# A change to a kernel

A Trainium2 kernel in Tile. Each change is traced through the code before it is run; then its result is given, and at the end why.

## The inputs

From the reference program:

~~~python
D_MODEL = 1024
BATCH = 1
SEQ = 2048
DEPTH = 1
D_MIX = D_MODEL
HEAD_DIM = 64
W_A = D_MIX // 4
W_B = D_MIX // 4
W_C = D_MIX - W_A - W_B
N_HEADS_A = W_A // HEAD_DIM
N_Q_HEADS = W_C // HEAD_DIM
GQA_GROUP = 4
N_KV_HEADS = N_Q_HEADS // GQA_GROUP
KV_W = N_KV_HEADS * HEAD_DIM
CHUNK = 128
CONV_WIDTH = 31
CONV_PAD = CONV_WIDTH // 2
WINDOW = 128
BLOCK = 128
N_BUCKETS = 32
MAX_DISTANCE = 128
LN_EPS = 1e-5
NEG_INF = -1e30
DEEPNORM_ALPHA = (2 * DEPTH) ** 0.25
DEEPNORM_BETA = (8 * DEPTH) ** -0.25
SPLITS = (W_A, W_A, W_A,
          W_B, W_B, W_B,
          W_C, KV_W, KV_W, W_C)
D_IN = 3 * W_A + 3 * W_B + 2 * W_C + 2 * KV_W
ATTN_WIDTH = 3 * D_MODEL // 4
N_ATTN_HEADS = ATTN_WIDTH // HEAD_DIM
CONV_WIDTH_2 = D_MODEL - ATTN_WIDTH
MIX_WIDTH = ATTN_WIDTH + CONV_WIDTH_2
IN_WIDTH = 4 * ATTN_WIDTH + 4 * CONV_WIDTH_2
CONV_K = 3
DILATED_PATTERNS = ((128, 1), (512, 4), (2048, 16))
ROPE_THETA = 10000.0
NORM_EPS = 1e-6
_drawn_inputs = setup_inputs
def setup_inputs(seed=0):
    out = dict(first_inputs(seed))
    for name, value in second_inputs(seed + 1).items():
        if name != "x":
            out[name + "_2"] = value
    return out
def setup_inputs(seed=0):
    import zlib
    import numpy as np
    out = dict(_drawn_inputs(seed))
    spreads = {}
    factors = {'gmlp_ln_g': 7.308,
     'gmlp_ln_b': 8.0,
     'b_spatial': 3.601,
     'conv_b': 8.0,
     'conv_ln_g': 6.17,
     'conv_ln_b': 8.0,
     'attn_sink': 64.0,
     'rel_bias': 3.238,
     'norm_pre_g_2': 3.735,
     'norm_post_g_2': 46.444}
    for name, (base, spread) in spreads.items():
        noise = np.random.default_rng([zlib.crc32(name.encode()), seed]).standard_normal(out[name].shape)
        drawn = base * np.exp(spread * noise) if base else spread * noise
        out[name] = __import__('jax').numpy.asarray(drawn.astype(out[name].dtype))
    for name, factor in factors.items():
        out[name] = (out[name] * factor).astype(out[name].dtype)
    return out
~~~

## The kernel

This version passes the check below. Parts that the changes do not touch are left out, as marked.

~~~python
import math
from contextlib import ExitStack
import numpy as np
import concourse.bass as bass
import concourse.tile as tile
from concourse import mybir
from concourse._compat import with_exitstack
from concourse.masks import make_identity
F = mybir.dt.float32
R = mybir.dt.float32r
AF = mybir.ActivationFunctionType
OP = mybir.AluOpType
AX = mybir.AxisListType
S = 2048
D = 1024
NEG = -1e30
ALPHA = 2.0 ** 0.25
GELU_C = math.sqrt(2.0 / math.pi)
@with_exitstack
def tile_hybrid(
    ctx: ExitStack,
    tc: tile.TileContext,
# ... lines 23 to 27 left out
):
# ... lines 29 to 33 left out
    P = ctx.enter_context(tc.tile_pool(name="sb", bufs=1))
    dram = ctx.enter_context(tc.tile_pool(name="dram", bufs=1, space=bass.MemoryType.DRAM))
    psum = ctx.enter_context(tc.tile_pool(name="psum", bufs=1, space=bass.MemoryType.PSUM))
    BANKS = {"A": 3, "B": 2, "C": 2, "D": 1}
    def bank(tag):
        return psum.tile([128, 512], F, tag=tag, name="ps" + tag, bufs=BANKS[tag])
    def big(name, ty=F):
        return P.tile([128, 4096], ty, tag="big", name=name, bufs=10)
    def t2(name, ty=F):
        return P.tile([128, 512], ty, tag="t2", name=name, bufs=7)
    def wt(tag, ty, bufs):
        return P.tile([128, 8, 128], ty, tag=tag, name=tag, bufs=bufs)
    def small(name, shape, bufs=1):
        return P.tile(shape, F, tag=name, name=name, bufs=bufs)
    def dma(dst, src):
        nc.sync.dma_start(dst, src)
    def col(ap, n, name):
        t = small(name, [128, n])
        dma(t, ap.rearrange("(e p) -> p e", p=128))
        return t
    def row(dst, ap):
        n = dst.shape[-1]
        dma(dst, bass.AP(tensor=ap.tensor, offset=ap.offset, ap=[[0, dst.shape[0]], [1, n]]))
    def sub_lo(eng, dst, src, hi):
        eng.tensor_tensor(dst, src, hi.bitcast(F), op=OP.subtract)
    def copy(dst, src, **kw):
        nc.scalar.activation(dst, src, AF.Copy, **kw)
    def transpose4(pt, src):
        for t in range(4):
            nc.tensor.transpose(pt[:, t * 128:t * 128 + 128], src(t), ident)
    ident = small("ident", [128, 128])
    make_identity(nc, ident)
    mhalf = small("mhalf", [128, 4])
    nc.vector.memset(mhalf, -0.5)
    def rsqrt(dst, v, tmp):
        n = v.shape[1]
        nc.gpsimd.tensor_tensor(dst, v, mhalf[:, :n], op=OP.pow)
        nc.vector.tensor_tensor(tmp, dst, dst, op=OP.mult)
        nc.vector.scalar_tensor_tensor(tmp, tmp, -0.5, v, op0=OP.mult, op1=OP.mult)
        nc.vector.scalar_tensor_tensor(dst, tmp, 1.5, dst, op0=OP.add, op1=OP.mult)
    def dt(name, shape):
        return dram.tile(shape, F, name=name)
    d_qhi, d_qlo = dt("d_qhi", [512, S]), dt("d_qlo", [512, S])
    d_khi, d_klo = dt("d_khi", [128, S]), dt("d_klo", [128, S])
    d_v1 = dt("d_v1", [16, 128, 256])
    d_gu = dt("d_gu", [256, S])
    d_sp, d_yb, d_bg = dt("d_sp", [256, S]), dt("d_yb", [256, S]), dt("d_bg", [256, S])
    d_cg = dt("d_cg", [512, S])
    d_x1 = dt("d_x1", [S, D])
    d_q2hi, d_q2lo = dt("d_q2hi", [768, S]), dt("d_q2lo", [768, S])
    d_k2hi, d_k2lo = dt("d_k2hi", [768, S]), dt("d_k2lo", [768, S])
    d_v2 = dt("d_v2", [S, 12, 128])
    d_g2, d_cv2, d_o2 = dt("d_g2", [768, S]), dt("d_cv2", [256, S]), dt("d_o2", [768, S])
    d_bias = dt("d_bias", [128, 4096])
    rstd_s = small("rstd_s", [128, 16])
    nmr_s = small("nmr_s", [128, 16])
    def split_weights(ap):
        raw, hi, lo = wt("wraw", F, 1), wt("whi", R, 3), wt("wlo", R, 3)
        dma(raw, ap.rearrange("(k p) c -> p k c", p=128))
        copy(hi, raw)
        sub_lo(nc.gpsimd, lo, raw, hi)
        return hi, lo
    def group(w, cols, rhs, by_chunk=False):
        n = len(cols)
        if by_chunk:
            wps = [split_weights(w[:, c0:c0 + 128]) for c0 in cols]
        for i in range(4 * n):
            c, e = divmod(i, n) if by_chunk else (i % 4, i // 4)
            if not by_chunk and c == 0:
                wp = split_weights(w[:, cols[e]:cols[e] + 128])
            hi, lo = wps[e] if by_chunk else wp
            xh, xl = rhs[c]
            ps = bank("A")
            for k in range(8):
                nc.tensor.matmul(ps, hi[:, k], xh[:, k], start=k == 0, stop=False)
                nc.tensor.matmul(ps, hi[:, k], xl[:, k], start=False, stop=False)
                nc.tensor.matmul(ps, lo[:, k], xh[:, k], start=False, stop=k == 7)
            yield c, e, slice(c * 512, c * 512 + 512), ps
    def silu2(dst, ps):
        t = t2("t")
        nc.scalar.activation(t, ps, AF.Tanh, scale=0.5)
        nc.vector.scalar_tensor_tensor(dst if dst is not None else t, t, 1.0, ps, op0=OP.add, op1=OP.mult)
        return t
    def gelu2(dst, ps):
        u = t2("u")
        nc.scalar.activation(u, ps, AF.Square)
        nc.vector.tensor_scalar(u, u, 0.044715, 1.0, op0=OP.mult, op1=OP.add)
        nc.vector.tensor_tensor(u, u, ps, op=OP.mult)
        nc.scalar.activation(u, u, AF.Tanh, scale=GELU_C)
        nc.vector.scalar_tensor_tensor(dst, u, 1.0, ps, op0=OP.add, op1=OP.mult)
    def token_norm(tag, chunk, eps, btag):
        st, mv = small(tag + "st", [128, 4, 6], 2), small(tag + "mv", [128, 4, 2], 2)
        ve, tmp, rs = small(tag + "ve", [128, 4], 2), small(tag + "vt", [128, 4], 2), small(tag + "rs", [128, 4], 2)
        pts = []
        for hf in range(2):
            pt = bank(btag)
            for t in range(2):
                for e in range(2):
                    tt = hf * 2 + t
                    nc.tensor.transpose(pt[:, t * 256 + e * 128:t * 256 + e * 128 + 128], chunk[:, e, tt * 128:tt * 128 + 128], ident)
            for t in range(2):
                nc.vector.bn_stats(st[:, hf * 2 + t], pt[:, t * 256:t * 256 + 256])
                nc.vector.bn_aggr(mv[:, hf * 2 + t], st[:, hf * 2 + t])
            pts.append(pt)
        nc.vector.tensor_scalar(ve, mv[:, :, 1], eps, None, op0=OP.add)
        rsqrt(rs, ve, tmp)
        def normed(dst, t):
            nc.vector.tensor_scalar(dst, pts[t // 2][:, (t % 2) * 256:(t % 2) * 256 + 256], mv[:, t, 0:1], rs[:, t:t + 1], op0=OP.subtract, op1=OP.mult)
        return normed
    XT, XC = [], []
    def load_x(c):
        xc = big("xc").rearrange("p (t d) -> p t d", t=4)
        for t in range(4):
            dma(xc[:, t], x[c * 512 + t * 128:c * 512 + t * 128 + 128])
        XC.append(xc)
    load_x(0)
    g_in, b_in = col(ln_in_g, 8, "g_in"), col(ln_in_b, 8, "b_in")
    load_x(1)
    first = group(w_in, (1280, 1408, 2304), XT, True)
    def first_gates():
        for _ in range(3):
            c, e, cs, ps = next(first)
            t = silu2(None, ps)
            dma(d_bg[e * 128:e * 128 + 128, cs] if e < 2 else d_cg[0:128, cs], t)
    for c in range(4):
        xc = XC[c]
# ... lines 160 to 162 left out
        for t in range(4):
            for hf in range(2):
                nc.vector.bn_stats(st[:, t, hf], xc[:, t, hf * 512:hf * 512 + 512])
            nc.vector.bn_aggr(mv[:, t], st[:, t].rearrange("p a b -> p (a b)"))
        nc.vector.tensor_scalar(ve, mv[:, :, 1], 1e-5, None, op0=OP.add)
        rsqrt(rstd_s[:, cs], ve, tmp)
        nc.vector.scalar_tensor_tensor(nmr_s[:, cs], mv[:, :, 0], -1.0, rstd_s[:, cs], op0=OP.mult, op1=OP.mult)
        for t in range(4):
            i = c * 4 + t
            if t % 2:
                nc.vector.tensor_scalar(xc[:, t], xc[:, t], mv[:, t, 0:1], rstd_s[:, i:i + 1], op0=OP.subtract, op1=OP.mult)
            else:
                nc.scalar.activation(xc[:, t], xc[:, t], AF.Identity, bias=nmr_s[:, i:i + 1], scale=rstd_s[:, i:i + 1])
        xh, xl = (big(q, R).rearrange("p (k t) -> p k t", k=8) for q in ("xh", "xl"))
        for d in range(8):
            pt = bank("B")
            transpose4(pt, lambda t: xc[:, t, d * 128:d * 128 + 128])
            u = t2("u")
            nc.vector.tensor_scalar(u, pt, g_in[:, d:d + 1], b_in[:, d:d + 1], op0=OP.mult, op1=OP.add)
            nc.scalar.activation(xh[:, d], pt, AF.Identity, bias=b_in[:, d:d + 1], scale=g_in[:, d:d + 1])
            sub_lo(nc.gpsimd, xl[:, d], u, xh[:, d])
        XT.append((xh, xl))
        if c < 2:
# ... lines 186 to 189 left out
    def glu(e, cs, ps):
        t = t2("t")
        nc.scalar.activation(t, ps, AF.Tanh, scale=0.5)
        nc.vector.scalar_tensor_tensor(y2[:, e, cs], t, 1.0, y2[:, e, cs], op0=OP.add, op1=OP.mult)
    y2 = big("y2").rearrange("p (e t) -> p e t", e=2)
    for c, e, cs, ps in group(w_in, (768, 1024, 896, 1152), XT):
        if e % 2 == 0:
            copy(y2[:, e // 2, cs], ps)
        else:
            glu(e // 2, cs, ps)
    sc = big("scr")
# ... lines 201 to 207 left out
    dma(cw_raw, conv_w[0])
    pt = bank("C")
    for e in range(2):
        nc.tensor.transpose(pt[:, e * 32:e * 32 + 31], cw_raw[:, e * 128:e * 128 + 128], ident[:31, :31])
    nc.vector.tensor_scalar(cwt, pt[:, 0:64].rearrange("p (e k) -> p e k", e=2)[:, :, 0:31], 0.5, None, op0=OP.mult)
    cb, clg, clb = col(conv_b[0], 2, "cb"), col(conv_ln_g[0], 2, "clg"), col(conv_ln_b[0], 2, "clb")
    clg2, clb2 = small("clg2", [128, 2]), small("clb2", [128, 2])
    nc.vector.tensor_scalar(clg2, clg, 0.5, None, op0=OP.mult)
    nc.vector.tensor_scalar(clb2, clb, 0.5, None, op0=OP.mult)
    def conv_steps():
        for c in range(4):
            cs = slice(c * 512, c * 512 + 512)
            for e in range(2):
                nc.vector.tensor_scalar(acc[:, e], y2[:, e, cs], cwt[:, e, 15:16], cb[:, e:e + 1], op0=OP.mult, op1=OP.add)
                for k in range(31):
                    if k == 15:
                        continue
                    a = max(0, 15 - k - c * 512)
                    z = min(512, S + 15 - k - c * 512)
# ... lines 227 to 235 left out
            for e in range(2):
                pt = bank("C")
                transpose4(pt, lambda t: yn[:, t, e * 128:e * 128 + 128])
                es = slice(e * 128, e * 128 + 128)
                cth, cu, bgt = t2("cth"), t2("cu"), t2("bgt")
                dma(bgt, d_bg[es, cs])
                nc.scalar.activation(cth, pt, AF.Tanh, bias=clb2[:, e:e + 1], scale=clg2[:, e:e + 1])
# ... lines 243 to 248 left out
    def behind(units, each=1):
        for u in units:
            yield u
            for _ in range(each):
                next(conv, None)
    for q in range(2):
        for c, e, cs, ps in behind(group(w_in, (q * 128, 512 + q * 128), XT, True), 2):
# ... lines 256 to 267 left out
    pt = bank("B")
# ... lines 269 to 272 left out
    pt = bank("D")
# ... lines 274 to 277 left out
    def put_q(rows, cs, ps):
        hi, lo = t2("qh", R), t2("ql", R)
        copy(hi, ps, scale=0.125)
        nc.vector.scalar_tensor_tensor(lo, ps, 0.125, hi.bitcast(F), op0=OP.mult, op1=OP.subtract)
        dma(d_qhi[rows, cs], hi.bitcast(F))
        dma(d_qlo[rows, cs], lo.bitcast(F))
# ... lines 284 to 342 left out
    def last_gates(n):
        for _ in range(n):
            c, e, cs, ps = next(last)
            t = silu2(None, ps)
            dma(d_cg[128 + e * 128:256 + e * 128, cs], t)
# ... lines 348 to 352 left out
    def split_wout(dst, raw, w, hf):
        raw = raw.rearrange("p (k c) -> p k c", k=8)
        hi, lo = (big(q, R).rearrange("p (k c) -> p k c", k=8) for q in ("woh", "wol"))
        src = w[:, hf * 512:hf * 512 + 512].rearrange("(k p) c -> p k c", p=128)
        for j in range(4):
            js = slice(2 * j, 2 * j + 2)
            dma(raw[:, js], src[:, js])
            copy(hi[:, js], raw[:, js])
            sub_lo(nc.vector if j % 2 else nc.gpsimd, lo[:, js], raw[:, js], hi[:, js])
        dst[0].append(hi)
        dst[1].append(lo)
    def out_proj(hf, mh, ml, wo, tag):
        ps = bank(tag)
        hi, lo = wo[0][hf], wo[1][hf]
        for k in range(8):
            nc.tensor.matmul(ps, mh[:, k], hi[:, k], start=k == 0, stop=False)
            nc.tensor.matmul(ps, mh[:, k], lo[:, k], start=False, stop=False)
            nc.tensor.matmul(ps, ml[:, k], hi[:, k], start=False, stop=k == 7)
        return ps
    T = [big("arena%d" % i) for i in range(6)]
    bias = T[0][:, 0:3072].rearrange("p (h k) -> p h k", h=8)
    ag, ab, pg, pb = T[0][:, 3072:4096], T[1][:, 3072:4096], T[5][:, 2048:3072], T[5][:, 3072:4096]
    XR = [T[5][:, 0:1024], T[5][:, 1024:2048], T[2][:, 3072:4096]]
    dma(bias, bass.AP(tensor=d_bias.tensor, offset=d_bias.offset + 127, ap=[[4095, 128], [512, 8], [1, 384]]))
    sink = small("sink", [128, 8])
    row(sink, attn_sink[0])
    def band(b):
        k0, k1 = max(b - 1, 0), min(b + 1, 15)
        return k0, k1 - k0 + 1
    def attn_load(b):
# ... lines 383 to 385 left out
        A = T[3 + b % 2]
        Y = A[:, 0:1024].rearrange("p (h t) -> p h t", h=8)
        XX = A[:, 1024:1792].rearrange("p (v t) -> p v t", v=2)
        KL = A[:, 1792:2176]
# ... lines 390 to 397 left out
    def val_load(b):
        k0, nk = band(b)
        bsl = slice(b * 128, b * 128 + 128)
        A = T[3 + b % 2]
        V = A[:, 2176:2944].rearrange("p (t d) -> p t d", t=3)
        cg, sy = A[:, 2944:3456], A[:, 3456:3968].rearrange("p (e t) -> p e t", e=4)
        dma(V[:, :nk], d_v1[k0:k0 + nk].rearrange("t p d -> p t d"))
        dma(cg.rearrange("p (e t) -> p e t", e=4), d_cg[:, bsl].rearrange("(e p) t -> p e t", p=128))
        dma(sy[:, 0:2], d_sp[:, bsl].rearrange("(e p) t -> p e t", p=128))
        dma(sy[:, 2:4], d_yb[:, bsl].rearrange("(e p) t -> p e t", p=128))
        return V.bitcast(R), cg, sy
    def scores1(b, loaded):
        k0, nk = band(b)
        n, ko = nk * 128, (k0 - (b - 1)) * 128
        Y, XX, KL = loaded
        s = T[1 + b % 2][:, 0:3072].rearrange("p (h k) -> p h k", h=8)
        m, dn, es = small("m", [128, 8], 2), small("dn", [128, 8], 2), small("es", [128, 8], 2)
        for h in range(8):
            kv = h // 4
            hr = slice(kv * 64, kv * 64 + 64)
            ps = bank("A")
            nc.tensor.matmul(ps[:, :n], Y[:, h], XX[:, kv, :n], start=True, stop=False)
            nc.tensor.matmul(ps[:, :n], Y[hr, h], KL[hr, :n], start=False, stop=True)
            nc.vector.tensor_tensor_reduce(
                out=s[:, h, :n], in0=ps[:, :n], in1=bias[:, h, ko:ko + n], scale=1.0, scalar=-3e38,
                op0=OP.add, op1=OP.max, accum_out=m[:, h:h + 1])
        for q in range(2):
            g = slice(4 * q, 4 * q + 4)
            nc.vector.tensor_tensor(m[:, g], m[:, g], sink[:, g], op=OP.max)
            nc.vector.tensor_tensor(es[:, g], sink[:, g], m[:, g], op=OP.subtract)
            nc.vector.tensor_scalar(m[:, g], m[:, g], -1.0, None, op0=OP.mult)
            for h in range(4 * q, 4 * q + 4):
                nc.scalar.activation(s[:, h, :n], s[:, h, :n], AF.Exp, bias=m[:, h:h + 1], accum_out=dn[:, h:h + 1])
# ... lines 431 to 436 left out
    def values1(b, s, loaded):
        k0, nk = band(b)
        V, cg, sy = loaded
        mh, ml = wt("whi", R, 3), wt("wlo", R, 3)
        mix = t2("mix")
        for kv in range(2):
            po = bank("D")
            for kt in range(nk):
                pt = bank("B")
                transpose4(pt, lambda g: s[:, 4 * kv + g, kt * 128:kt * 128 + 128])
                th, tl = t2("pTh", R), t2("pTl", R)
                copy(th, pt)
                sub_lo(nc.vector, tl, pt, th)
                vv = V[:, kt, kv * 128:kv * 128 + 128]
                nc.tensor.matmul(po, vv, th, start=kt == 0, stop=False)
                nc.tensor.matmul(po, vv, tl, start=False, stop=kt == nk - 1)
            ot = t2("ot")[0:64].rearrange("p (a b t) -> p a b t", a=2, b=2)
            p4 = po.rearrange("p (a b t) -> p a b t", a=2, b=2)
            copy(ot, p4[64:128])
            for pr in range(2):
                nc.vector.tensor_tensor(mix[pr * 64:pr * 64 + 64, kv * 256:kv * 256 + 256].rearrange("p (a t) -> p a t", a=2), p4[0:64, :, pr], ot[:, :, pr], op=OP.add)
        nc.vector.tensor_tensor(mix, mix, cg, op=OP.mult)
        for q, sc_, src in ((0, 0.25, sy), (1, 0.5, mix.rearrange("p (e t) -> p e t", e=4))):
            qs = slice(4 * q, 4 * q + 4)
            copy(mh[:, qs], src, scale=sc_)
            nc.vector.scalar_tensor_tensor(ml[:, qs], src, sc_, mh[:, qs].bitcast(F), op0=OP.mult, op1=OP.subtract)
        return mh, ml
    def output1(b, mixed):
# ... lines 465 to 472 left out
        nc.vector.bn_aggr(mv, st.rearrange("p a b -> p (a b)"))
        nc.vector.tensor_scalar(sm[:, 0:1], mv[:, 1:2], 1e-5, None, op0=OP.add)
        rsqrt(sm[:, 1:2], sm[:, 0:1], sm[:, 2:3])
        nc.vector.tensor_scalar(xr, xr, mv[:, 0:1], sm[:, 1:2], op0=OP.subtract, op1=OP.mult)
# ... lines 477 to 479 left out
    def residual(b):
        xr = XR[b % 3]
        dma(xr, x[b * 128:b * 128 + 128])
        nc.scalar.activation(xr, xr, AF.Identity, bias=nmr_s[:, b:b + 1], scale=rstd_s[:, b:b + 1])
        nc.gpsimd.tensor_tensor(xr, xr, ag, op=OP.mult)
        nc.gpsimd.tensor_tensor(xr, xr, ab, op=OP.add)
# ... lines 486 to 496 left out
    row(pb, post_ln_b[0])
    nc.vector.tensor_scalar(ag, ag, ALPHA, None, op0=OP.mult)
    nc.vector.tensor_scalar(ab, ab, ALPHA, None, op0=OP.mult)
    def r4(t):
        return t.rearrange("p (r i) -> p r i", r=4)
    def at(t, rs, w):
        return t[rs].rearrange("p (r i) -> p r i", r=4)[:, :, 128 * w:128 * w + 128]
    g2 = col(norm_pre_g_2, 8, "g2")
    HT = []
    def norm2(w):
        xc = big("xc2").rearrange("p (r d) -> p r d", r=4)
        src = d_x1[w * 512:w * 512 + 512].rearrange("(p r) d -> p r d", r=4)
        for r in range(4):
            dma(xc[:, r], src[:, r])
        hh, hl = (big(q, R).rearrange("p (k t) -> p k t", k=8) for q in ("hh", "hl"))
        ms, mq = small("ms", [128, 4], 2), small("mq", [128, 4, 2], 2)
# ... lines 513 to 519 left out
        for t in range(4):
            nc.vector.tensor_scalar(xc[:, t], xc[:, t], rs[:, t:t + 1], None, op0=OP.mult)
        for d in range(8):
            pt = bank("B")
            transpose4(pt, lambda t: xc[:, t, d * 128:d * 128 + 128])
            copy(hh[:, d], pt, scale=g2[:, d:d + 1])
            nc.vector.scalar_tensor_tensor(hl[:, d], pt, g2[:, d:d + 1], hh[:, d].bitcast(F), op0=OP.mult, op1=OP.subtract)
        HT.append((hh, hl))
    def gates2(cols):
        for w, e, _, ps in group(w_in_2, cols, HT, True):
            t = silu2(None, ps)
            r0 = cols[e] - 2304
            dma(at(d_g2, slice(r0, r0 + 128), w), r4(t))
            yield
    def ahead(gen, n):
        for _ in range(n):
            next(gen)
    mixed = None
    for b in range(17):
        s_now, vals = s_next, vv_next
# ... lines 540 to 564 left out
    for j in range(3):
        for c0, sc_, dhi, dlo in ((0, 0.125, d_q2hi, d_q2lo), (768, 1.0, d_k2hi, d_k2lo)):
            for w, e, ws, ps in group(w_in_2, (c0 + j * 256, c0 + j * 256 + 128), HT):
                sw, tt = rw2[:, step % 4], rw2[:, 4 + step % 4]
                step += 1
                hi, lo = t2("rhi", R), t2("rlo", R)
                for q in range(4):
                    copy(sw[(q ^ 1) * 32:(q ^ 1) * 32 + 32], ps[q * 32:q * 32 + 32])
                nc.vector.tensor_tensor(tt, ps, cs_t[:, 0, ws], op=OP.mult)
                nc.gpsimd.tensor_tensor(sw, sw, cs_t[:, 1, ws], op=OP.mult)
                nc.vector.tensor_tensor(tt, tt, sw, op=OP.add)
                copy(hi, tt, scale=sc_)
                nc.vector.scalar_tensor_tensor(lo, tt, sc_, hi.bitcast(F), op0=OP.mult, op1=OP.subtract)
                rsl = slice(j * 256 + e * 128, j * 256 + e * 128 + 128)
                dma(at(dhi, rsl, w), r4(hi).bitcast(F))
                dma(at(dlo, rsl, w), r4(lo).bitcast(F))
        for w, e, ws, ps in group(w_in_2, (1536 + j * 256, 1664 + j * 256), HT):
            vf = t2("vf")
            copy(vf, ps)
            pt = bank("B")
            transpose4(pt, lambda r: vf[:, r * 128:r * 128 + 128])
            for q in range(2):
                vt = t2("vt2", R)
                src = pt[:, q * 256:q * 256 + 256].rearrange("p (v d) -> p v d", v=4)
                v4 = vt.rearrange("p (v d) -> p v d", v=4)
                copy(v4[:, :, 64:128], src)
                sub_lo(nc.vector, v4[:, :, 0:64], src, v4[:, :, 64:128])
                dst = d_v2[w * 512:w * 512 + 512, 4 * j + 2 * e:4 * j + 2 * e + 2].rearrange("(p r) h d -> p r h d", r=4)[:, 2 * q:2 * q + 2]
                dma(dst, vt.rearrange("p (r h d) -> p r h d", r=2, h=2).bitcast(F))
    cw2, cw2r = small("cw2", [128, 2, 3]), t2("cw2r")[0:3, 0:256]
    dma(cw2r, conv_w_2)
    pt = bank("B")
    for e in range(2):
        nc.tensor.transpose(pt[:, e * 4:e * 4 + 3], cw2r[:, e * 128:e * 128 + 128], ident[:3, :3])
    nc.vector.tensor_copy(cw2, pt[:, 0:8].rearrange("p (e k) -> p e k", e=2)[:, :, 0:3])
    for j in range(2):
        u = big("u2").rearrange("p (k t) -> p k t", k=8)
        o = 3072 + j * 128
        for w, e, _, ps in group(w_in_2, (o, o + 512), HT):
            us = u[:, 2:6, 128 * w:128 * w + 128]
            if e == 0:
                copy(us, r4(ps))
            else:
                nc.vector.tensor_tensor(us, us, r4(ps), op=OP.mult)
        nc.vector.memset(u[:, 0:2, 0:1], 0.0)
        nc.vector.tensor_copy(u[:, 0:2, 1:512], u[:, 4:6, 0:511])
        for k in range(4):
            nc.vector.tensor_scalar(u[:, k], u[:, k], cw2[:, j, 0:1], None, op0=OP.mult)
            for i in (1, 2):
                nc.vector.scalar_tensor_tensor(u[:, k], u[:, k + i], cw2[:, j, i:i + 1], u[:, k], op0=OP.mult, op1=OP.add)
        for w, e, _, ps in group(w_in_2, (o + 256, o + 768), HT):
            ys = u[:, 0:4, 128 * w:128 * w + 128]
            if e == 0:
                nc.vector.tensor_tensor(ys, ys, r4(ps), op=OP.mult)
            else:
                t = silu2(None, ps)
                nc.vector.tensor_tensor(ys, ys, r4(t), op=OP.mult)
        dma(d_cv2[j * 128:j * 128 + 128], u[:, 0:4].rearrange("p r i -> p (r i)"))
    for _ in gates2((2688, 2816, 2944)):
        pass
    cst = wt("wraw", F, 1).rearrange("p a b -> p (a b)")
    mask1, same, dm, mask23 = cst[:, 0:256], cst[:, 256:384], cst[:, 384:388], cst[:, 512:1024]
    dma(mask1, c_mask1)
    dma(mask23, c_mask23)
    dma(cst[:, 256:388], c_same)
    YN, ZZ, VV = big("YN", R), big("ZZ", R), big("VV", R)
    VB, VC = (VV[:, q * 2048:q * 2048 + 2048].rearrange("p (n d) -> p n d", n=16) for q in range(2))
    PA, PB = big("PA"), big("PB")
    P1 = [PA[:, 0:2048], PA[:, 2048:4096], PB[:, 0:2048]]
    gp2, rp2 = PB[:, 2048:3072], PB[:, 3072:4096]
    PC = [big("PC%d" % i) for i in range(3)]
    sums_t = wt("whi", F, 3).rearrange("p a b -> p (a b)")
    heads = {}
    def load_qk(h):
        hs = slice(h * 64, h * 64 + 64)
        odd = h % 2
        hr, lr = slice(odd * 64, odd * 64 + 64), slice(64 - odd * 64, 128 - odd * 64)
        YX = big("YX", R)
        Yp, Xp = YX[:, 0:2048], YX[:, 2048:4096]
        Yn, Zp = YN[:, odd * 2048:odd * 2048 + 2048], ZZ[:, (h // 2 % 2) * 2048:(h // 2 % 2) * 2048 + 2048]
        dma(Yp[hr].bitcast(F), d_q2hi[hs])
        dma(Yp[lr].bitcast(F), d_q2lo[hs])
        if not odd:
            dma(Zp.bitcast(F), d_k2lo[h * 64:h * 64 + 128])
        dma(Xp[0:64].bitcast(F), d_k2hi[hs])
        dma(Xp[64:128].bitcast(F), d_k2hi[hs])
        nc.vector.tensor_copy(Yn.rearrange("p (b r i) -> p b r i", r=4, i=32), Yp.bitcast(F).rearrange("p (r b i) -> p b r i", r=4, i=32))
        heads[h] = (Yp, Xp, Yn, Zp[hr], hr)
    def load_vc(h):
        for r in range(4):
            dma(VC[:, r * 4:r * 4 + 4].bitcast(F), d_v2[:, h].rearrange("(w p r) d -> r p w d", r=4, p=128)[r])
    def load_vb(h):
        for r in range(4):
            dma(VB[r * 32:r * 32 + 32].bitcast(F), d_v2[:, h].rearrange("(b i r) d -> r i b d", r=4, i=32)[r])
    def exchange(dst, src):
        Z, C = small("Z", [128, 4, 2, 4], 2), small("C", [128, 4, 2, 4], 2)
        nc.vector.tensor_tensor(Z, src.unsqueeze(1).to_broadcast([128, 4, 2, 4]), dm.unsqueeze(2).unsqueeze(3).to_broadcast([128, 4, 2, 4]), op=OP.mult)
        pe = bank("D")[:, 0:32]
        nc.tensor.matmul(pe, same, Z.rearrange("p r w b -> p (r w b)"), start=True, stop=True)
        nc.vector.tensor_tensor(C, pe.rearrange("p (r w b) -> p r w b", r=4, w=2), dm.unsqueeze(1).unsqueeze(2).to_broadcast([128, 4, 2, 4]), op=OP.mult)
        nc.vector.tensor_reduce(dst, C, op=OP.add, axis=AX.X)
    class Unit:
        def __init__(self, u):
            self.u = u
            self.h, self.half = divmod(u, 2)
            self.w0 = 2 * self.half
            self.p1 = P1[u % 3].rearrange("p (b k) -> p b k", b=8)
            self.po = {}
        def pc(self, r, w):
            n0 = 128 * self.w0 + 128
            n, o = (n0, r * n0) if w == self.w0 else (n0 + 128, 4 * n0 + r * (n0 + 128))
            return PC[self.u % 3][:, o:o + n]
        def own1(self, i):
            return 0 if 8 * self.half + i else 128
        def score1(self, i):
            if i == 0:
# ... lines 681 to 683 left out
            b = 8 * self.half + i
            ps = bank("A")
            t0 = 0 if b else 1
            n = (2 - t0) * 128
            bsl = slice(b * 128, b * 128 + 128)
            ks = slice(b - 1 + t0, b + 1)
            nc.tensor.matmul(ps[:, :n], Yn[:, bsl], X4[:, ks], start=True, stop=False)
            nc.tensor.matmul(ps[:, :n], Yn[hr, bsl], Z4[:, ks], start=False, stop=True)
            nc.vector.tensor_tensor_reduce(
                out=self.p1[:, i, t0 * 128:256], in0=ps[:, :n], in1=mask1[:, t0 * 128:256], scale=1.0, scalar=-3e38,
                op0=OP.add, op1=OP.max, accum_out=self.X1[:, 0, i:i + 1])
        def score2(self, i):
            Yp, Xp, Yn, Zp, hr = heads[self.h]
            w, r = self.w0 + i // 4, i % 4
            ps = bank("A")
            n = 128 * w + 128
            qs = slice(r * 512 + w * 128, r * 512 + w * 128 + 128)
            nc.tensor.matmul(ps[:, :n], Yp[:, qs], Xp[:, r * 512:r * 512 + n], start=True, stop=False)
            nc.tensor.matmul(ps[:, :n], Yp[hr, qs], Zp[:, r * 512:r * 512 + n], start=False, stop=True)
            k = r * 2 + i // 4
            nc.vector.tensor_tensor_reduce(
                out=self.pc(r, w), in0=ps[:, :n], in1=mask23[:, 512 - n:512], scale=1.0, scalar=-3e38,
                op0=OP.add, op1=OP.max, accum_out=self.X2[:, 0, k:k + 1])
        def maxima(self):
            M, nm = small("M", [128, 8], 2), small("nm", [128, 2, 8], 3)
            self.nm = nm
            exchange(M.rearrange("p (r w) -> p r w", r=4), self.X1[:, 0].rearrange("p (w b) -> p w b", b=4))
            nc.vector.tensor_tensor(M, M, self.X2[:, 0], op=OP.max)
            nc.vector.tensor_scalar(nm[:, 1], M, -1.0, None, op0=OP.mult)
            exchange(nm[:, 0].rearrange("p (w b) -> p b w", b=4), nm[:, 1].rearrange("p (r w) -> p w r", r=4))
        def exp1(self, i):
            v = self.p1[:, i, self.own1(i):256]
            nc.scalar.activation(v, v, AF.Exp, bias=self.nm[:, 0, i:i + 1], accum_out=self.X1[:, 1, i:i + 1])
        def exp2(self, i):
            w, r = self.w0 + i // 4, i % 4
            k = r * 2 + i // 4
            v = self.pc(r, w)
            nc.scalar.activation(v, v, AF.Exp, bias=self.nm[:, 1, k:k + 1], accum_out=self.X2[:, 1, k:k + 1])
        def put1(self, w):
            wl = 4 * (w - self.w0)
            po = self.po[w] = bank("C")
            th, tl = (wt(q, R, 3).rearrange("p a b -> p (a b)") for q in ("whi", "wlo"))
            for j, blk in enumerate((((0, 1), (1, 0), (2, 1), (3, 0)), ((1, 1), (2, 0), (3, 1), (0, 0)))):
                if w == 0 and j:
                    blk = blk[:3]
                pt = bank("B")
                for i, (b, own) in enumerate(blk):
                    nc.tensor.transpose(pt[:, i * 128:i * 128 + 128], self.p1[:, wl + b, own * 128:own * 128 + 128], ident)
                n = len(blk) * 128
                js = slice(j * 512, j * 512 + n)
                copy(th[:, js], pt[:, :n])
                sub_lo(nc.vector, tl[:, js], pt[:, :n], th[:, js])
                yield
            p4 = po.rearrange("p (r b i) -> p r b i", r=4, b=4)
            for si, (kb, src, b0, nb) in enumerate(((0, 0, 0, 2), (2, 256, 2, 2), (1, 512, 1, 2), (3, 768, 3, 1), (-1, 896, 0, 1))):
                if 4 * w + kb < 0:
                    continue
                for T_ in (th, tl):
                    rhs = T_[:, src:src + nb * 128].rearrange("p (b r i) -> p r b i", b=nb, r=4)
                    nc.tensor.matmul(p4[:, :, b0:b0 + nb], VB[:, 4 * w + kb], rhs, start=si == 0 and T_ is th, stop=False)
            yield
        def put2(self, w):
            po = self.po[w]
            blocks = [(r, kb) for r in range(4) for kb in range(w + 1)]
            for j in range(w + 1):
                pt = bank("B")
                for i, (r, kb) in enumerate(blocks[4 * j:4 * j + 4]):
                    nc.tensor.transpose(pt[:, i * 128:i * 128 + 128], self.pc(r, w)[:, kb * 128:kb * 128 + 128], ident)
                th, tl = t2("pTh", R), t2("pTl", R)
                copy(th, pt)
                sub_lo(nc.vector, tl, pt, th)
                for i, (r, kb) in enumerate(blocks[4 * j:4 * j + 4]):
                    o = po[:, r * 128:r * 128 + 128]
                    nc.tensor.matmul(o, VC[:, r * 4 + kb], th[:, i * 128:i * 128 + 128], start=False, stop=False)
                    nc.tensor.matmul(o, VC[:, r * 4 + kb], tl[:, i * 128:i * 128 + 128], start=False, stop=j == w and i == 3)
                yield
            ot = sums_t[0:64, (w % 2) * 512:(w % 2) * 512 + 512]
            copy(ot, po[64:128])
            nc.vector.tensor_tensor(ot, po[0:64], ot, op=OP.add)
            dma(at(d_o2, slice(self.h * 64, self.h * 64 + 64), w), r4(ot))
            yield
        def sums(self):
            h, half, w0 = self.h, self.half, self.w0
            if h % 2 == 0:
                den[half] = small("den%d" % half, [128, 2, 8], 2)
            dn = den[half][:, h % 2]
            exchange(dn.rearrange("p (r w) -> p r w", r=4), self.X1[:, 1].rearrange("p (w b) -> p w b", b=4))
            nc.vector.tensor_tensor(dn, dn, self.X2[:, 1], op=OP.add)
            if h % 2 == 0:
                return
            nc.vector.reciprocal(den[half], den[half])
            pt = bank("D")
            nc.tensor.transpose(pt[0:16, 0:128], den[half].rearrange("p h k -> p (h k)"), ident)
            rt = small("rt", [16, 128])
            copy(rt, pt[0:16, 0:128])
            d_rd = dt("d_rd%d" % self.u, [16, 128])
            dma(d_rd, rt)
            for q in range(2):
                dma(rp2[q * 64:q * 64 + 64], bass.AP(tensor=d_rd.tensor, offset=d_rd.offset + q * 1024, ap=[[0, 64], [1, 1024]]))
            es = slice((h - 1) * 64, h * 64 + 64)
            gsl = d_g2[es].rearrange("p (r i) -> p r i", r=4)[:, :, w0 * 128:w0 * 128 + 256]
            g4 = gp2.rearrange("p (r i) -> p r i", r=4)
            dma(g4, gsl)
            nc.gpsimd.tensor_tensor(gp2, gp2, rp2, op=OP.mult)
            dma(gsl, g4)
    den = {}
    events = []
    def at_time(t, f, *a):
        events.append((t, len(events), f, a))
    LAG = 0.6
    for u in range(24):
        U = Unit(u)
        n0 = 128 * U.w0 + 128
        cols = [1024, 1024, 4 * n0, 4 * (n0 + 128)]
        tot = float(sum(cols))
        ends = np.cumsum([0] + cols) / tot
        for q in range(4):
            a, d = ends[q], (ends[q + 1] - ends[q])
            for i in range(4):
                k = (q % 2) * 4 + i
                at_time(u - 1 + a + d * i / 4, U.score1 if q < 2 else U.score2, k)
                at_time(u + a + d * i / 4, U.exp1 if q < 2 else U.exp2, k)
            w = U.w0 + q % 2
            gen = U.put1(w) if q < 2 else U.put2(w)
            n = 3 if q < 2 else w + 2
            for i in range(n):
                at_time(u + a + LAG + d * i / n * 0.999, next, gen, None)
        at_time(u - 0.0001, U.maxima)
        at_time(u + 1.1, U.sums)
    for h in range(12):
        at_time(2 * h - 2.5 if h else -2, load_qk, h)
        at_time(2 * h - 0.61 + LAG if h else -0.2, load_vb, h)
        at_time(2 * h + LAG + 1e-3 if h else -0.4, load_vc, h)
    wo2 = [], []
    fin = {}
    def load_wout2(hf):
        split_wout(wo2, big("wor"), w_out_2, hf)
    def load_gain():
        fin["g"] = wt("wraw", F, 1).rearrange("p a b -> p (a b)")
        row(fin["g"], norm_post_g_2)
    def load_out2(w):
        xr = big("xr2").rearrange("p (r d) -> p r d", r=4)
        mx = big("mx").rearrange("p (e r t) -> p e r t", e=8, r=4)
        gt = big("gt")[:, 0:3072].rearrange("p (e r t) -> p e r t", e=6, r=4)
        for e in range(2):
            dma(mx[:, 6 + e], at(d_cv2, slice(e * 128, e * 128 + 128), w))
        for e in range(5):
            es = slice(e * 128, e * 128 + 128)
            dma(mx[:, e], at(d_o2, es, w))
            dma(gt[:, e], at(d_g2, es, w))
        es = slice(640, 768)
        dma(mx[:, 5], at(d_o2, es, w))
        dma(gt[:, 5], at(d_g2, es, w))
        for r in range(4):
            dma(xr[:, r], d_x1[w * 512:w * 512 + 512].rearrange("(p r) d -> p r d", r=4)[:, r])
        fin[w] = xr, mx, gt
    def out2(w, r):
        xr, mx, gt = fin[w]
        gp = fin["g"]
        nc.gpsimd.tensor_tensor(mx[:, 0:6, r], mx[:, 0:6, r], gt[:, :, r], op=OP.mult)
        mh, ml = wt("whi", R, 3), wt("wlo", R, 3)
        copy(mh, mx[:, :, r], scale=0.5)
        nc.vector.scalar_tensor_tensor(ml, mx[:, :, r], 0.5, mh.bitcast(F), op0=OP.mult, op1=OP.subtract)
        sm, sv = small("fsm", [128, 2], 2), small("fsv", [128, 4], 2)
        pss = []
        for hf in range(2):
            ps = out_proj(hf, mh, ml, wo2, "AC"[hf])
            nc.scalar.activation(t2("junk"), ps, AF.Square, accum_out=sm[:, hf:hf + 1])
            pss.append(ps)
        nc.vector.tensor_tensor(sv[:, 0:1], sm[:, 0:1], sm[:, 1:2], op=OP.add)
        nc.vector.tensor_scalar(sv[:, 0:1], sv[:, 0:1], 1.0 / D, 1e-6, op0=OP.mult, op1=OP.add)
        rsqrt(sv[:, 1:2], sv[:, 0:1], sv[:, 2:3])
        for hf in range(2):
            hsl = slice(hf * 512, hf * 512 + 512)
            yo = t2("yo")
            nc.vector.scalar_tensor_tensor(yo, pss[hf], sv[:, 1:2], gp[:, hsl], op0=OP.mult, op1=OP.mult)
            nc.gpsimd.tensor_tensor(xr[:, r, hsl], xr[:, r, hsl], yo, op=OP.add)
        dma(out[w * 512:w * 512 + 512].rearrange("(p r) d -> p r d", r=4)[:, r], xr[:, r])
    at_time(22.2, load_wout2, 0)
    at_time(23.05, load_wout2, 1)
    at_time(23.4, load_gain)
    at_time(23.41, load_out2, 0)
    at_time(23.9, load_out2, 1)
    for w in range(4):
        if w > 1:
            at_time(25 + w - 1.4, load_out2, w)
        for r in range(4):
            at_time(25 + w + 0.25 * r, out2, w, r)
    for t, _, f, a in sorted(events, key=lambda e: e[:2]):
        f(*a)
def _consts():
# ... lines 875 to 877 left out
    inv = (f(10000.0) ** (-np.arange(32, dtype=f) * f(2.0) / f(64))).astype(f)
    ang = (t.astype(f)[None, :] * inv[:, None]).astype(f).astype(np.float64)
    cos, sin = np.cos(ang).astype(f), np.sin(ang).astype(f)
    cos = np.concatenate([cos] * 4, 0)
# ... lines 882 to 889 left out
    hot[32, n > 128] = 1.0
    tq = np.arange(128)[:, None]
    o, r, i = np.meshgrid(np.arange(2), np.arange(4), np.arange(32), indexing="ij")
    dist = 4 * (tq % 32) + tq // 32 - (128 * (o - 1) + 4 * i + r).reshape(1, -1)
    mask1 = np.where((dist >= 0) & (dist <= 128), 0.0, NEG).astype(f)
    dist = tq - (np.arange(512)[None, :] - 384)
    mult = ((dist >= 0) & (dist <= 128)).astype(int) + ((dist >= 0) & (dist % 4 == 0))
    mask23 = np.where(mult == 0, NEG, np.where(mult == 2, math.log(2.0), 0.0)).astype(f)
    q = np.arange(128)[:, None]
    same = q % 32 == np.arange(128)[None, :] % 32
    d = np.arange(4)[None, :] == q // 32
    same = np.concatenate([same, d], 1).astype(f)
    return {"c_cos": cos, "c_sin": sin, "c_hot": hot, "c_mask1": mask1, "c_mask23": mask23, "c_same": same}
_INS = ['x', 'ln_in_g', 'ln_in_b', 'w_in', 'gmlp_ln_g', 'gmlp_ln_b', 'w_spatial', 'b_spatial', 'conv_w', 'conv_b',
        'conv_ln_g', 'conv_ln_b', 'attn_sink', 'rel_bias', 'w_out', 'post_ln_g', 'post_ln_b', 'norm_pre_g_2',
        'w_in_2', 'conv_w_2', 'w_out_2', 'norm_post_g_2']
_CONSTS = ['c_cos', 'c_sin', 'c_hot', 'c_mask1', 'c_mask23', 'c_same']
_OUTS = [((1, 2048, 1024), 'float32')]
def _build(inputs):
    import concourse.bacc as _bacc
    import concourse.tile as _tile
    nc = _bacc.Bacc("TRN2", target_bir_lowering=False, num_devices=1)
    arrays, args = {}, []
    given = dict(inputs)
    given.update(_consts())
    for name in _INS + _CONSTS:
        a = np.ascontiguousarray(given[name])
        arrays[f"in_{name}_dram"] = a
        args.append(nc.dram_tensor(f"in_{name}_dram", a.shape, mybir.dt.from_np(a.dtype), kind="ExternalInput").ap())
    for i, (shape, dtype) in enumerate(_OUTS):
        args.append(nc.dram_tensor(f"out_{i}_dram", shape, mybir.dt.from_np(np.dtype(dtype)), kind="ExternalOutput").ap())
# ... lines 921 to 923 left out
def kernel(**inputs):
    from concourse.bass_utils import run_bass_kernel_spmd as _run
    nc, arrays = _build(inputs)
    r = _run(nc, [arrays], core_ids=[0])
    return r.results[0]["out_0_dram"]
~~~

## The check

Each version is built for the chip and then run in the instruction-level simulator with its race detector on. The run must end, and the outputs must be finite and agree with the reference within bounds. A version can fail by a data race, a semaphore race, a deadlock, NaN or inf, wrong values, a read of memory that it has not written, or a refusal by the build. The simulator fills memory that was never written with NaN and refuses most reads of bytes that still belong to an earlier tile. Tile gives a tile its slot at its first write; tiles of one tag take their slots in the order in which the code first writes them, while other ready work may be reordered; a deadlock over slots is found when the kernel is built.

## Change 1, to the kernel above

~~~diff
--- before.py
+++ after.py
@@ -790,7 +790,7 @@
     events = []
     def at_time(t, f, *a):
         events.append((t, len(events), f, a))
-    LAG = 0.6
+    LAG = 0.8
     for u in range(24):
         U = Unit(u)
         n0 = 128 * U.w0 + 128
~~~

### Trace

1. The diff has one hunk. `LAG` goes from 0.6 to 0.8. It moves the event times of `put1`/`put2` (`u + a + LAG + ...`), `load_vb` (`2 * h - 0.61 + LAG`) and `load_vc` (`2 * h + LAG + 1e-3`). Touched indirectly: P1/PC arenas, VB/VC, PSUM tags B and C, `sums_t`, DRAM `d_o2`. Scores, exps, `maxima`, `sums`, `load_qk`, `load_wout2`, `load_gain`, `load_out2` and `out2` keep their times.

2. Event grid. For an even unit, `w0 = 0`, `n0 = 128`, `cols = [1024, 1024, 512, 1024]`, total 3584, `ends = 0, 0.286, 0.571, 0.714, 1`. For an odd unit, `n0 = 384`, `cols = [1024, 1024, 1536, 2048]`, total 5632, `ends = 0, 0.182, 0.364, 0.636, 1`. Code order is the sorted event order, and Tile derives its dependencies from that order.

3. Does a later score overwrite probabilities before they are transposed? `P1[u % 3]` and `PC[self.u % 3]` are next written by unit u+3, from time u+2. Puts of unit u end before u+1+0.8 = u+1.8. For u=0 the last put is below 1.8 and unit 3 scores from 2. For u=20 the pair is 21.8 and 22. Closed by the 0.2 of slack.

4. Are puts still after their exps? Each exp of section q lies in [u+a, u+a+d), with d at most 0.364; the put of that section starts at u+a+0.8. Closed.

5. VB: the last `put1` of unit 2h-1 is below 2h-1+0.364+0.8 = 2h+0.164; `load_vb` is at 2h+0.19; the first `put1` of unit 2h is at 2h+0.8. VC: the last `put2` of unit 2h-1 is below 2h+0.8, `load_vc` at 2h+0.801, first use at 2h+1.371. For h=0 the loads at -0.2 and -0.4 precede 0.8. All closed, since these terms move with `LAG`.

6. Bank C, two slots: unit u has `po` for w0 and w0+1; both are read out before u+1.8, when unit u+1 starts its `put1`. The end meets `out2`, which takes C through `"AC"[hf]` at 25; unit 23's puts end below 24.8. Closed.

7. Are all rows of `d_o2` stored before the output loads fetch them? Those loads are fixed: `at_time(23.41, load_out2, 0)` and `at_time(23.9, load_out2, 1)`. The last head, h=11, comes from units 22 and 23. Unit 22, w=0: q=2, a=0.571, d=0.143, n = w+2 = 2. The events are 22+0.571+0.8 = 23.371 and 23.371+0.0714 = 23.443. The first `next` runs the j=0 block up to its `yield`; the second runs `dma(at(d_o2, ...), r4(ot))`. So the store falls at 23.443.

8. That is after 23.41. At the old value the store fell at 23.243, before the load. Now `load_out2(0)` runs `es = slice(640, 768)` and `dma(mx[:, 5], at(d_o2, es, w))`, covering heads 10 and 11. Head 10's window 0 was stored by unit 20 near 21.44, but rows 704..767 of window 0 have no earlier writer anywhere: only unit 22 writes them. Tile sees a read followed by a write, so it orders the store behind the load; the opposite order cannot arise. The load reads unwritten DRAM on every schedule.

9. Window 1: unit 22, q=3, a=0.714, n=3, final at 22+0.714+0.8+0.190 = 23.705, before 23.9. Windows 2 and 3 are stored below 24.8 and loaded at 25.6 and 26.6. Only window 0 fails.

10. Can the new read-before-write edge close a slot cycle first? `mx` is the seventh new "big" tile after two triples of `wor`, `woh`, `wol`. Slots come free from YX of head 10, PC0, YX of head 11, YN, ZZ, both `wor` tiles and PA, none needing the held-back store. `ot` waits in `sums_t`, while `po` is already read. No cycle appears.

11. Forecast: the first fault, certain on every schedule, is a load of 64 rows of `d_o2`, window 0, never written at that point. The simulator's NaN fill would then spread through `mx` into the outputs, so a report as NaN is the close alternative; the unwritten read itself comes first.

Verdict before the run: it reads memory that it has not written, or goes out of bounds (chance of passing: 3 in 100).

### Result

The version produced NaN or inf.

~~~text
NonfiniteError: d_o2_88 has 32768 nan elements, 50%
~~~

## Trying a fix

Step 7 found this fault. The message's 32768 nan elements in `d_o2_88` are 64 rows times 512 columns, half of the 128-row window 0 slice that `load_out2` reads: rows 704..767. The load's time must follow the store's, by the same 0.2.

~~~diff
--- before.py
+++ after.py
@@ -863,5 +863,5 @@
     at_time(23.05, load_wout2, 1)
     at_time(23.4, load_gain)
-    at_time(23.41, load_out2, 0)
+    at_time(22.81 + LAG, load_out2, 0)
     at_time(23.9, load_out2, 1)
     for w in range(4):
~~~

The load moves to 23.61, after the store at 23.443, and its distance to unit 22's puts is that of the passing kernel. It stays before 23.9, so the order of the "big" tiles is unchanged. `gt` still waits for the release of `PC1`, whose last read near 23.705 comes later in code in both versions and needs nothing from `gt`. Window 1 is stored by 23.705. A slot cycle remains a small risk. Chance of passing: 92 in 100.

The patched version passed the check.

The run bears out the cause and the cure: with the load at 23.61 the store at 23.443 precedes it, so Tile makes the load wait. The patched version was not run on a chip. `LAG = 0.8` stays whole. Only the load's earlier place in code order is given up.

Two readings in the forecast are false. "whose last read near 23.705 comes later in code in both versions": 23.705 is the store step. The last read of `PC1` falls at 23.609, which is before the load at 23.61 in the patched version. "`gt` still waits for the release of `PC1`": first writes run `mx`, `gt`, `xr`, so by step 10's list `gt` is the eighth and can take the eighth free slot. It is `xr` that needs `PC1`.

`at_time(23.9, load_out2, 1)` is still a fixed time; its store falls at 23.705, so it needs no mending at this value.

## Why change 1 failed

Tile orders accesses of the same bytes of a DRAM tile, where one of the two writes, by the order in which the code issues them, and here the sorted event times are that order. A load that sorts before the only store of its rows is not made to wait for that store; the store is held behind the load.

Before the change, `LAG = 0.6` put the store at 23.243, ahead of the fixed load at 23.41.

A chip would be harmed too (not run): the load would take whatever that DRAM held in place of head 11's first window.

The trace in hindsight. The forecast named the right load and rows, but its verdict, a read of unwritten memory, was not the kind reported: the run reported NaN. Steps 7 and 8 hold and decide the case.

One claim fails. Step 11: "the unwritten read itself comes first"; the message is a NonfiniteError on `d_o2`, so the unwritten bytes were reported as NaN at the load's source, before any spread through `mx`.

Step 10 found no slot cycle by listing free slots without running the schedule. The failing version built and reached this load, and the patched version passed, which settles that doubt for both. Steps 7 and 8 rest on printed lines, except that no left-out line writes `d_o2`, which the NaN count bears out.

To carry over. When a constant shifts only some events of a code-order schedule, compare each shifted store or load with the unshifted accesses of the same bytes wherever one of the two writes, the last unit included, because Tile keeps whichever order the code issues.
